# A change to a kernel

A Trainium2 kernel in raw Bass. Each change is traced through the code before it is run; then its result is given, and at the end why.

## The inputs

From the reference program:

~~~python
D_MODEL = 2048
BATCH = 1
SEQ = 512
DEPTH = 2
DEC_BATCH = 1
DEC_SEQ = 32
PAST_LEN = 1024
CHUNK = 64
N_META = 16
N_A_LAYERS = DEPTH // 2
N_B_LAYERS = DEPTH - N_A_LAYERS
DN_HEAD_DIM = 128
DN_QK_HEADS = D_MODEL // 128
DN_V_HEADS = 2 * DN_QK_HEADS
DN_QK_W = DN_QK_HEADS * DN_HEAD_DIM
DN_V_W = DN_V_HEADS * DN_HEAD_DIM
CONV_W = 4
CONV_DIM = 2 * DN_QK_W + DN_V_W
DN_IN = CONV_DIM + DN_V_W + 2 * DN_V_HEADS
FX_HEAD_DIM = 128
FX_HEADS = D_MODEL // FX_HEAD_DIM
FX_W = FX_HEADS * FX_HEAD_DIM
FX_Q_BLOCK = 128
KV_IN = 2 * FX_W + FX_HEADS
EPS = 1e-6
kernel_name = 'yoco_deltanet_fox_stream_step'
_drawn_inputs = setup_inputs
def setup_inputs(seed: int = 0) -> dict:
    key = jax.random.key(seed)
    ks = jax.random.split(key, 24)
    f32 = jnp.float32
    def nrm(k, shape, scale):
        return jax.random.normal(k, shape, f32) * scale
    dt = jnp.exp(jax.random.uniform(ks[12], (N_A_LAYERS, DN_V_HEADS), f32,
                                    math.log(1e-3), math.log(1e-1)))
    return {
        'x_prompt': nrm(ks[0], (BATCH, SEQ, D_MODEL), 1.0),
        'x_sample': nrm(ks[1], (DEC_BATCH, DEC_SEQ, D_MODEL), 1.0),
        'cache_k': nrm(ks[2], (DEC_BATCH, PAST_LEN, FX_HEADS, FX_HEAD_DIM), 1.0),
        'cache_v': nrm(ks[3], (DEC_BATCH, PAST_LEN, FX_HEADS, FX_HEAD_DIM), 1.0),
        'cache_logf': jax.nn.log_sigmoid(2.5 + nrm(ks[4], (DEC_BATCH, PAST_LEN, FX_HEADS), 1.0)),
        'state_delta': nrm(ks[5], (N_A_LAYERS, DEC_BATCH, DN_V_HEADS, DN_HEAD_DIM, DN_HEAD_DIM),
                           DN_HEAD_DIM ** -0.5),
        'state_conv': nrm(ks[6], (N_A_LAYERS, DEC_BATCH, CONV_W - 1, CONV_DIM), 1.0),
        'meta_tokens': nrm(ks[7], (N_META, D_MODEL), 1.0),
        'a_norm_g': 1.0 + nrm(ks[8], (N_A_LAYERS, D_MODEL), 0.02),
        'a_w_in': nrm(ks[9], (N_A_LAYERS, D_MODEL, DN_IN), D_MODEL ** -0.5),
        'a_conv_w': nrm(ks[10], (N_A_LAYERS, CONV_W, CONV_DIM), CONV_W ** -0.5),
        'a_a_log': jnp.log(jax.random.uniform(ks[11], (N_A_LAYERS, DN_V_HEADS), f32, 1.0, 16.0)),
        'a_dt_bias': dt + jnp.log(-jnp.expm1(-dt)),
        'a_out_norm_g': 1.0 + nrm(ks[13], (N_A_LAYERS, DN_HEAD_DIM), 0.02),
        'a_w_out': nrm(ks[14], (N_A_LAYERS, DN_V_W, D_MODEL), DN_V_W ** -0.5),
        'kv_norm_g': 1.0 + nrm(ks[15], (D_MODEL,), 0.02),
        'kv_w': nrm(ks[16], (D_MODEL, KV_IN), D_MODEL ** -0.5),
        'kv_f_bias': jax.random.uniform(ks[17], (FX_HEADS,), f32, 1.0, 4.0),
        'kv_k_norm_g': 1.0 + nrm(ks[18], (FX_HEAD_DIM,), 0.02),
        'b_norm_g': 1.0 + nrm(ks[19], (N_B_LAYERS, D_MODEL), 0.02),
        'b_w_in': nrm(ks[20], (N_B_LAYERS, D_MODEL, 2 * FX_W), D_MODEL ** -0.5),
        'b_q_norm_g': 1.0 + nrm(ks[21], (N_B_LAYERS, FX_HEAD_DIM), 0.02),
        'b_w_out': nrm(ks[22], (N_B_LAYERS, FX_W, D_MODEL), FX_W ** -0.5),
    }
def setup_inputs(seed=0):
    import zlib
    import numpy as np
    out = dict(_drawn_inputs(seed))
    spreads = {}
    factors = {'cache_logf': 3.528,
     'a_out_norm_g': 5.21,
     'kv_norm_g': 2.737,
     'kv_k_norm_g': 3.001,
     'b_norm_g': 8.0,
     'b_q_norm_g': 8.0}
    for name, (base, spread) in spreads.items():
        noise = np.random.default_rng([zlib.crc32(name.encode()), seed]).standard_normal(out[name].shape)
        drawn = base * np.exp(spread * noise) if base else spread * noise
        out[name] = __import__('jax').numpy.asarray(drawn.astype(out[name].dtype))
    for name, factor in factors.items():
        out[name] = (out[name] * factor).astype(out[name].dtype)
    return out
~~~

## The kernel

This version passes the check below. Parts that the changes do not touch are left out, as marked.

~~~python
from contextlib import ExitStack
import concourse.bass as bass
from concourse import mybir
ALU = mybir.AluOpType
ACT = mybir.ActivationFunctionType
AX = mybir.AxisListType
F32 = mybir.dt.float32
F32R = mybir.dt.float32r
P = 128
D = 2048
KT = D // P
N_META = 16
SEQ = 512
PROMPT = N_META + SEQ
SAMPLE = 32
NTOK = PROMPT + SAMPLE
HALF = NTOK // 2
PAST = 1024
EPS = 1e-6
HD = 128
PAIRS = 16
VH = 2 * PAIRS
CONV_W = 4
CONV_TILES = 4 * PAIRS
CONV_DIM = CONV_TILES * P
V_W = VH * HD
OFF_K, OFF_V, OFF_Z, OFF_B = D, 2 * D, CONV_DIM, CONV_DIM + V_W
C = 64
UNITS = 10
# ... lines 30 to 43 left out
FH = 16
GH = FH
# ... lines 46 to 51 stand in the diff
SKEW = 0
# ... lines 53 to 76 left out
class Order:
    def __init__(self, steps, ahead, subs):
        self.steps = steps
        self.subs = subs
        self.ahead = ahead
        self.index, self.count = {}, {}
        for s in steps:
# ... lines 84 to 99 stand in the diff
                return self.p == 0
            if s[0] == "load" and s[1] >= self.order.subs:
                return self.front and self.split
            if s[0] in ("scale", "split") and s[1] < 2:
                return self.fixed and self.p == 0
            if s[0] in ("scale", "split") and s[1] >= self.order.subs:
                return self.front and self.split
            return self.has(s[0])
        return [s for s in self.order.steps if runs(s)]
    def turns_before(self, kind):
        if kind in ("osplit", "part"):
            return 0
        return self.p if kind in self.order.ahead else self.p - 1
class Signal:
    def __init__(self, sem, kind, per=1):
        self.sem, self.kind, self.per = sem, kind, per
# ... lines 116 to 118 left out
        value = (turn.turns_before(self.kind) - ago) * each + i * self.per + (self.per if n is None else n)
        return None if turn.fixed and value <= 0 else (self.sem, value)
class Solved:
    def __init__(self, sem):
        self.sem = sem
    def after(self, turn, n=FS_OPS, ago=0):
        return self.sem, FS_OPS * (turn.p - 1 - ago) + n
class Bank:
    def __init__(self, taken):
        self.taken = taken
# ... lines 129 to 137 left out
        before = [s for s in turn.before.steps if s[0] in turn.order.ahead or not (turn.fixed and turn.p == 1)]
# ... lines 139 to 143 left out
    return bass.AP(tensor=scratch.tensor, offset=0, ap=[[P, P], [UNIT_STEP, UNITS], [1, P]])
def half_units(scratch, h):
    return bass.AP(tensor=scratch.tensor, offset=C * h * (P + 1), ap=[[P, C], [UNIT_STEP, UNITS], [1, C]])
def diagonal_blocks(scratch):
    return bass.AP(tensor=scratch.tensor, offset=0, ap=[[BLOCK_STEP, BLOCKS16], [P, B16], [1, B16]])
class Semaphores:
    def __init__(self, nc):
        self.nc, self.held = nc, []
    def semaphore(self, name):
        self.held.append(self.nc.alloc_semaphore(name=name))
# ... lines 154 to 162 left out
PAIR_PLACES = {
# ... lines 164 to 200 left out
LAST_PAIR_PLACES = {
# ... lines 202 to 245 left out
    for kind, at in places.items():
# ... lines 247 to 249 left out
def pair_order(places):
# ... lines 251 to 254 left out
        "load": [(n,) for n in range(SUBS + RAW_RING)], "split": [(n,) for n in range(SUBS + 2)], "evac": tiles, "tap": [(t, w) for t in range(4) for w in range(CONV_W)],
# ... lines 256 to 262 left out
    return place(places, arguments, SUBS * KSUB, set(list(arguments)[:list(arguments).index("tab")]), SUBS)
def batch(b, l=0):
# ... lines 265 to 277 stand in the diff
        rows = sb("rows", [P, 2, D])
# ... lines 279 to 281 left out
        wab = sb("wab", [P, KT, 2 * VH])
        gate_in = sb("gate_in", [64, 2])
        sq = sb("sq", [P, 2, NTOK])
        xn = sb("xn", [P, 2, NTOK])
# ... lines 286 to 288 left out
        gat = sb("gat", [64, 4, NTOK])
# ... lines 290 to 294 left out
        glast_in = sb("glast_in", [64, UNITS, VH])
# ... lines 296 to 306 left out
        rooted = sem("rooted")
# ... lines 308 to 310 left out
        low = sem("low")
        ab_step = sem("ab_step")
        gate_a = sem("gate_a")
        gate_v = sem("gate_v")
# ... lines 315 to 320 stand in the diff
        tiles = [(P, [(io["meta_tokens"], 0, N_META, 0), (x_p, 0, P - N_META, N_META)])]
        tiles += [(P, [(x_p, P * i - N_META, P, 0)]) for i in range(1, 4)]
# ... lines 323 to 328 stand in the diff
                sp.dma_start(vec_rows[16 * n:16 * n + 16, :], src.rearrange("(k p) -> k p", p=P)).then_inc(small_in, 16)
# ... lines 330 to 338 left out
            sp.dma_start(gate_in[32:64, 0:1], io["a_a_log"].rearrange("l h -> h l")).then_inc(small_in, 16)
            sp.dma_start(gate_in[32:64, 1:2], io["a_dt_bias"].rearrange("l h -> h l")).then_inc(small_in, 16)
            for i, (_, parts) in enumerate(tiles):
                if i >= 2:
                    sp.wait_ge(turned, 2 + 4 * (i - 1))
                for n, (src, r0, nr, at) in enumerate(parts):
                    d = sp.dma_start(rows[at:at + nr, i % 2, :], src[r0:r0 + nr, :])
                    d.then_inc(row_in[i % 2], 16)
# ... lines 347 to 359 stand in the diff
            pe.wait_ge(small_in, SMALL)
            nc.tensor.transpose(banks[6][:, 0:51], vec_rows[:, :], ident[0:51, 0:51])
# ... lines 362 to 379 left out
            for k in range(KT):
                pe.wait_ge(squared, k + 1)
                for h in range(2):
# ... lines 383 to 405 stand in the diff
            act.wait_ge(turned, 2)
            nc.scalar.activation(keep["vec"][:], banks[6][:, 0:51], ACT.Copy)
            nc.scalar.activation(keep["hist"][:].rearrange("p w t -> p (w t)"), banks[6][:, 64:256], ACT.Copy)
            nc.scalar.activation(keep["cw"][:].rearrange("p w t -> p (w t)"), banks[7][:, 0:256], ACT.Copy,
                                 scale=0.5).then_inc(took_small, 1)
            col = 0
            for i, (nr, _) in enumerate(tiles):
                for q in (0, 2):
                    act.wait_ge(turned, 2 + 4 * i + q + 1)
                    nc.scalar.activation(hT[:, 4 * q:4 * q + 4, col:col + nr],
# ... lines 416 to 424 stand in the diff
            act.wait_ge(summed, KT)
            act.wait_ge(gate_v, 1)
            for h in range(2):
                m = nc.scalar.activation(rt[:, h * HALF:(h + 1) * HALF], banks[4 + h][:, 0:HALF], ACT.Sqrt,
                                         bias=eps[:, 0:1], scale=1.0 / D)
            m.then_inc(rooted, 1)
# ... lines 431 to 454 stand in the diff
        @block.vector
        def _(dve):
            def low_part(k):
                dve.wait_ge(high, k + 1)
                nc.vector.tensor_tensor(xl[:, k, :], xn[:, k % 2, :], xh[:, k, :].bitcast(F32),
                                        ALU.subtract).then_inc(low, 1)
            nc.vector.memset(eps[:], EPS).then_inc(gate_v, 1)
            col = 0
            for i, (nr, _) in enumerate(tiles):
                for q in (1, 3):
                    dve.wait_ge(turned, 2 + 4 * i + q + 1)
                    nc.vector.tensor_copy(hT[:, 4 * q:4 * q + 4, col:col + nr],
                                          banks[q].rearrange("p (k t) -> p k t", k=4)[:, :, 0:nr]).then_inc(took_v, 1)
                col += nr
            nc.vector.memset(GT[:], 0.0)
            nc.vector.memset(scan[32:64, :], 1.0).then_inc(ones_set, 1)
# ... lines 471 to 476 stand in the diff
            dve.wait_ge(inverted, 1)
            dve.wait_ge(took_a, 10)
            for k in range(KT):
                if k >= 2:
                    dve.wait_ge(high, k - 1)
                    dve.wait_ge(low, k - 1)
                    dve.wait_ge(ab_step, k - 1)
                nc.vector.scalar_tensor_tensor(out=xn[:, k % 2, :], in0=hT[:, k, :], scalar=keep["vec"][:, k:k + 1],
# ... lines 485 to 490 stand in the diff
            nc.vector.tensor_scalar(b[:, 1, :], b[:, 0, :], 1.0, None, ALU.add).then_inc(gate_v, 1)
# ... lines 492 to 505 left out
# ... lines 506 to 521 stand in the diff
                nc.vector.tensor_copy(Gs[r, 0], G[r, 1 - h])
                nc.vector.tensor_copy(Gs[r, 3], gl[r, h])
# ... lines 524 to 526 left out
            nc.vector.tensor_tensor(Gs[:, 2], Gs[:, 3], tabs[:, :, 0:10], ALU.subtract).then_inc(gate_v, 1)
# ... lines 528 to 532 left out
def delta_layer(nc, top, io, keep, scratch):
    order, last_order = pair_order(PAIR_PLACES), pair_order({**PAIR_PLACES, **LAST_PAIR_PLACES})
    with ExitStack() as ctx:
        def sb(name, shape, dt=F32):
            return ctx.enter_context(nc.sbuf_tensor(name, shape, dt))
        def sem(name):
# ... lines 539 to 553 stand in the diff
        cqk = sb("cqk", [P, 2, NPAD])
        cv = sb("cv", [P, UNITS, 2, C])
# ... lines 556 to 588 left out
        w_in = [sem(f"w_in{i}") for i in range(RAW_RING)]
        hi_made, lo_made, sub_used = sem("hi_made"), sem("lo_made"), sem("sub_used")
# ... lines 591 to 600 left out
        rooted = signal("rooted2", "root")
# ... lines 602 to 627 left out
        bank_e = [
# ... lines 629 to 632 left out
            Bank({"kkq": (lambda g: g % 2 == 1, kkq_took), "knat": (lambda g: g % 2 == 0, kc_made),
                  "vnat": (lambda g: g % 2 == 1, bv_made), "inv2": (lambda b, l: True, t_made),
# ... lines 635 to 641 stand in the diff
            body(Turn(order, PAIRS - 1))
            body(Turn(last_order, PAIRS, front=False, before=order, early=True))
# ... lines 644 to 650 left out
        def _(sp):
            w = io["a_w_in"].rearrange("l (k p) n -> p (l k) n", p=P)
            w_out = io["a_w_out"].rearrange("l (k p) n -> p (l k) n", p=P)
            def body(turn):
                for step in turn.steps():
                    what, *a = step
                    if what == "load":
                        p, n = turn.p + a[0] // SUBS, a[0] % SUBS
# ... lines 659 to 666 stand in the diff
                                     ).then_inc(w_in[n % RAW_RING], 16)
                    elif what == "oload":
                        k, = a
                        if k == 0:
# ... lines 671 to 673 left out
                            sp.wait_ge(o_out.sem, 16 * min(EARLY_K // 2, PAIRS - 1))
# ... lines 675 to 719 left out
        def _(pe):
# ... lines 721 to 723 left out
            def body(turn):
                p = turn.p
                for step in turn.steps():
                    what, *a = step
                    if what == "kstep":
# ... lines 729 to 735 stand in the diff
                            wait(pe, o_lo.after(turn, KSUB * n + k))
# ... lines 737 to 835 left out
        def _(act):
            def body(turn):
                p = turn.p
                again = not (turn.fixed and p == 1)
                for step in turn.steps():
# ... lines 841 to 855 stand in the diff
# ... lines 856 to 858 left out
                    elif what == "evac":
# ... lines 860 to 866 stand in the diff
                        nc.scalar.activation(x[:, HIST:HIST + HALF], b[0][:, 0:HALF], ACT.Copy)
# ... lines 868 to 870 left out
                        nc.scalar.activation(x[:, SAMP0:SAMP0 + HIST], hist[:, :, bass.ds(tile, 1)].rearrange("p w t -> p (w t)"),
                                             ACT.Copy).then_inc(xp_made.sem, 1)
# ... lines 873 to 882 left out
                    elif what == "root":
                        t, = a
                        wait(act, sumsq.after(turn, t))
                        for e in range(2):
                            m = nc.scalar.activation(root[:, e * NPAD // 2:(e + 1) * NPAD // 2], E[e][:, 0:NPAD // 2],
                                                     ACT.Sqrt, bias=eps[:, 0:1])
# ... lines 889 to 895 stand in the diff
                            m = nc.scalar.activation(zt[:, h * HALF:(h + 1) * HALF], b[h][:, 0:HALF], ACT.Tanh, scale=0.5)
# ... lines 897 to 969 left out
        def _(dve):
# ... lines 971 to 973 left out
            def body(turn):
                p = turn.p
                again = not (turn.fixed and p == 1)
                for step in turn.steps():
# ... lines 978 to 984 stand in the diff
# ... lines 985 to 988 left out
# ... lines 989 to 995 stand in the diff
                            s = slice(e * HALF, (e + 1) * HALF)
# ... lines 997 to 1213 left out
def project_back(nc, top, io, keep, tag, plan, o_dram, w, residual, held=0, out=None):
    raw_ring, split_ring, o_ring = 4, 2, 4
# ... lines 1216 to 1219 left out
    done = [sum(final[:i]) for i in range(len(plan) + 1)]
# ... lines 1221 to 1223 left out
    with ExitStack() as ctx:
        def sb(name, shape, dt=F32):
# ... lines 1226 to 1239 stand in the diff
        rows = sb("rows", [P, 4, P])
        rows_s = sb("rows_s", [SAMPLE, P])
        eps = sb("eps", [P, 1])
        w_in = [sem(f"w_in{i}") for i in range(raw_ring)]
# ... lines 1244 to 1246 left out
        o_hi, o_lo, hi_made, lo_made, sub_used = (sem(x) for x in ("o_hi", "o_lo", "hi_made", "lo_made", "sub_used"))
        x_hi, x_lo = sem("x_hi"), sem("x_lo")
        h_made, squared, summed, turned, copied = (sem(x) for x in ("h_made", "squared", "summed", "turned", "copied"))
        rooted, start, rows_out = sem("rooted"), sem("start"), sem("rows_out")
# ... lines 1251 to 1260 left out
        def _(sp):
            def part(g):
                if g >= len(subs):
                    return
# ... lines 1265 to 1271 stand in the diff
                for n, _ in enumerate(js):
                    for k in o_tiles(first[i] + n):
                        at = k - held
                        if at >= o_ring:
                            sp.wait_ge(o_lo, at - o_ring + 1)
                        sp.dma_start(o_raw[:, at % o_ring, used], o_dram[k][:, used]).then_inc(o_in[at % o_ring], 16)
# ... lines 1278 to 1324 left out
        def _(act):
            def split(g):
                if g >= len(subs):
                    return
# ... lines 1329 to 1335 stand in the diff
                for n, _ in enumerate(js):
                    g = first[i] + n
                    for k in o_tiles(g):
                        at = k - held
                        act.wait_ge(o_in[at % o_ring], 16 * (at // o_ring + 1))
                        nc.scalar.activation(oh[:, at, used], o_raw[:, at % o_ring, used], ACT.Copy).then_inc(o_hi, 1)
# ... lines 1342 to 1368 left out
            else:
                act.wait_ge(rows_out, 32 * KT)
        @block.vector
        def _(dve):
            nc.vector.memset(eps[:], EPS).then_inc(start, 1)
            def split(g):
# ... lines 1375 to 1381 stand in the diff
                m = plan[i][0]
                nc.vector.tensor_tensor(keep["xl"][:, m], h[:, i % 2], keep["xh"][:, m].bitcast(F32), ALU.subtract).then_inc(x_lo, 1)
# ... lines 1384 to 1417 left out
BLOCKS = SEQ // P + 1
# ... lines 1419 to 1429 left out
HEAD_PLACES = {
# ... lines 1431 to 1451 left out
LAST_HEAD_PLACES = {
# ... lines 1453 to 1477 left out
def attention_layer(nc, top, io, keep, scratch):
    order, last_order = head_order(HEAD_PLACES), head_order({**HEAD_PLACES, **LAST_HEAD_PLACES})
    raw_ring, split_ring = 4, 2
    with ExitStack() as ctx:
        def sb(name, shape, dt=F32):
            return ctx.enter_context(nc.sbuf_tensor("b_" + name, shape, dt))
        def sem(name):
# ... lines 1485 to 1498 stand in the diff
        zt, znew, zs = sb("zt", [P, NTOK]), sb("znew", [P, NTOK]), sb("zs", [P, NTOK])
# ... lines 1500 to 1511 left out
        r, fcol = keep["r"], keep["fcol"]
# ... lines 1513 to 1524 left out
        w_in = [sem(f"w_in{i}") for i in range(raw_ring)]
        scaled, hi_made, lo_made, sub_used, start = (sem(x) for x in ("scaled", "hi_made", "lo_made", "sub_used", "start"))
# ... lines 1527 to 1531 left out
        rooted, inverted = signal("rooted", "root"), signal("inverted", "recip")
# ... lines 1533 to 1571 left out
        def _(sp):
            kv = io["kv_w"].rearrange("(k p) n -> p k n", p=P)
            wb = io["b_w_in"].rearrange("l (k p) n -> p (l k) n", p=P)
            def body(turn):
                if not turn.front:
                    return
                p = turn.p
                sources = [(kv, P * p), (kv, D + P * p), (wb, P * p), (wb, D + P * p)]
                for n in range(SUBS_B):
                    if not (turn.fixed and SUBS_B * p + n < raw_ring):
# ... lines 1582 to 1588 stand in the diff
                        sp.dma_start(fb[:], io["kv_f_bias"].rearrange("(h o) -> h o", o=1)).then_inc(small, 16)
                        sp.dma_start(cl_rows, io["cache_logf"].rearrange("b (c p) h -> p (b c) h", p=P)).then_inc(small, 16)
                if turn.fixed and p == 0:
                    gates_out()
# ... lines 1593 to 1730 left out
        def _(act):
# ... lines 1732 to 1745 left out
            def body(turn):
                p = turn.p
                again = not (turn.fixed and p == 1)
                for step in turn.steps():
# ... lines 1750 to 1752 left out
                    if what == "split":
                        n, = a
# ... lines 1755 to 1761 stand in the diff
# ... lines 1762 to 1764 left out
                    elif what == "tanh":
                        wait(act, raw_made.after(turn, 3))
                        wait(act, gate.after(turn, ago=1))
                        nc.scalar.activation(zt[:, N_META:], raw[:, 3, N_META:], ACT.Tanh, scale=0.5).then_inc(z_tanh.sem, 1)
# ... lines 1769 to 1846 left out
        def _(dve):
# ... lines 1848 to 1885 left out
            def body(turn):
                p = turn.p
                again = not (turn.fixed and p == 1)
                for step in turn.steps():
# ... lines 1890 to 1897 left out
                    if what == "scale":
# ... lines 1899 to 1910 stand in the diff
                        dve.wait_ge(sub_used, SUBS_B * p + 2 * t + 2)
# ... lines 1912 to 1944 left out
                        nc.vector.tensor_copy(fq[:, None, :], keep["fcol"][:, bass.ds(p - 1, 1), :]).then_inc(kq_made.sem, 1)
# ... lines 1946 to 1991 left out
def trunk(nc, io):
    with ExitStack() as top:
        def sb(name, shape, dt=F32):
            return top.enter_context(nc.sbuf_tensor(name, shape, dt))
# ... lines 1996 to 1998 left out
# ... lines 1999 to 2005 stand in the diff
        io["h1"] = dram("h1", (KT, P, NTOK))
        sems = Semaphores(nc)
        w_out = [io[n].rearrange("l (k p) n -> p (l k) n", p=P) for n in ("a_w_out", "b_w_out")]
        with ExitStack() as part:
            for n in ("xh", "xl"):
                keep[n] = part.enter_context(nc.sbuf_tensor(n, [P, KT, NTOK], F32R))
            with ExitStack() as first:
                keep["tabs"] = first.enter_context(nc.sbuf_tensor("tabs", [P, PAIRS, 70], F32))
# ... lines 2014 to 2029 left out
    io = {n[3:]: nc.dram_tensor(n, a.shape, F32, kind="ExternalInput").ap() for n, a in arrays.items()}
    for n, shape in OUTPUTS:
        io[n] = nc.dram_tensor("out_" + n, shape, F32, kind="ExternalOutput").ap()
# ... lines 2033 to 2035 left out
~~~

## The check

Each version is built for the chip and then run in the instruction-level simulator with its race detector on. The run must end, and the outputs must be finite and agree with the reference within bounds. A version can fail by a data race, a semaphore race, a deadlock, NaN or inf, wrong values, a read of memory that it has not written, or a refusal by the build. The simulator fills memory that was never written with NaN and refuses most reads of bytes that still belong to an earlier tile. The race detector takes semaphore waits and drains, with what follows from them, as order. Queue order serves between TensorE's matmuls and transposes, except in the row-tile case below; on another engine it does not order a compute instruction's write after an earlier compute instruction's read, whatever the distance. It also counts as data races, when nothing orders them, two engines on one PSUM bank and 32-partition quadrant, reads included; two matmuls from different row tiles of one tiling mode into one bank and quadrant; and two Pool instructions in which different Q7 cores both read or both write the same 16 partitions, the cores being counted from each operand's start partition. A wait on an engine's compute instruction covers its earlier compute instructions. Most reads of SBUF or PSUM bytes last written under another tensor's name are refused, padding included.

## Change 1, to the kernel above

~~~diff
--- before.py
+++ after.py
@@ -46,6 +46,7 @@
 KSUB = 8
 SUBS = 12
 RAW_RING, SPLIT_RING = 3, 2
+AHEAD_LOADS, AHEAD_SPLITS, AHEAD_SUBS = 7, 5, 4
 EARLY_K = 2 * KSUB
 EARLY = SUBS // 2
 O_SLOTS = 4
@@ -84,16 +85,19 @@
             self.index[s] = self.count.get(s[0], 0)
             self.count[s[0]] = self.index[s] + 1
 class Turn:
-    def __init__(self, order, p, front=True, behind=True, split=True, before=None, early=False):
+    def __init__(self, order, p, front=True, behind=True, split=True, before=None, early=False, done=(0, 0, 0)):
         self.order, self.p, self.front, self.behind, self.split, self.early = order, p, front, behind, split, early
         self.before = before or order
         self.fixed = isinstance(p, int)
+        self.done = dict(zip(("load", "split", "kstep"), done))
     def has(self, kind):
         if kind in ("kstep", "load", "split"):
             return self.front or self.early
         return self.front if kind in self.order.ahead else self.behind
     def steps(self):
         def runs(s):
+            if s[0] in self.done and s[1] < self.done[s[0]]:
+                return False
             if self.early and s[0] in ("load", "split"):
                 return (RAW_RING if s[0] == "load" else SPLIT_RING) <= s[1] < self.order.subs
             if s[0] == "load" and s[1] < RAW_RING:
@@ -265,13 +269,16 @@
     return list(range(5 * b, 5 * b + 5 if (b, l) != (1, LEVELS - 1) else TAIL))
 def group(g):
     return list(range(4 * g, min(4 * g + 4, UNITS)))
+def wait_from(engine, signal, value):
+    if value > 0:
+        engine.wait_ge(signal, value)
 def norm_and_gates(nc, top, io, keep, scratch):
     with ExitStack() as ctx:
         def sb(name, shape, dt=F32):
             return ctx.enter_context(nc.sbuf_tensor(name, shape, dt))
         def sem(name):
             return top.semaphore(name)
-        banks = [ctx.enter_context(nc.psum_tensor(f"p1_bank{i}", [P, 512], F32)) for i in range(8)]
+        banks = keep["main"] + [ctx.enter_context(nc.psum_tensor(f"p1_bank{i}", [P, 512], F32)) for i in range(4, 8)]
         const, xh, xl = keep["const"], keep["xh"], keep["xl"]
         ident, ones = const["ident"], const["ones"]
         hT = sb("hT", [P, KT, NTOK])
@@ -315,6 +322,9 @@
         gate_p = sem("gate_p")
         ones_set = sem("ones_set")
         stored = sem("p1_stored")
+        w_raw, w_hi, w_lo = keep["w_raw"], keep["w_hi"], keep["w_lo"]
+        w_in = [sem(f"p1_w_in{i}") for i in range(RAW_RING)]
+        w_high, w_low, sub_used = sem("p1_w_high"), sem("p1_w_low"), sem("p1_sub_used")
         block = ctx.enter_context(nc.Block())
         x_p = io["x_prompt"].rearrange("b t d -> (b t) d")
         x_s = io["x_sample"].rearrange("b t d -> (b t) d")
@@ -323,6 +333,13 @@
         tiles += [(N_META + SAMPLE, [(x_p, SEQ - N_META, N_META, 0), (x_s, 0, SAMPLE, N_META)])]
         @block.sync
         def _(sp):
+            w = io["a_w_in"].rearrange("l (k p) n -> p (l k) n", p=P)
+            def load_w(g):
+                if g >= RAW_RING:
+                    sp.wait_ge(w_low, g - RAW_RING + 1)
+                column = (0, OFF_K, OFF_V, OFF_V + P)[g // 2]
+                k0 = KSUB * (g % 2)
+                sp.dma_start(w_raw[:, g % RAW_RING], w[:, k0:k0 + KSUB, column:column + P]).then_inc(w_in[g % RAW_RING], 16)
             sp.dma_start(keep["const_all"][:], io["consts"]).then_inc(small_in, 16)
             for n, name in enumerate(("a_norm_g", "kv_norm_g", "b_norm_g")):
                 src = io[name] if name == "kv_norm_g" else io[name].rearrange("l d -> (l d)")
@@ -347,13 +364,20 @@
                 if i == 0:
                     sp.dma_start(wab[:], io["a_w_in"].rearrange("l (k p) n -> p (l k) n", p=P)[:, :, OFF_B:OFF_B + 2 * VH]
                                  ).then_inc(wab_in, 16)
+            for g in range(RAW_RING):
+                load_w(g)
             sp.wait_ge(took_a, 10)
             sp.wait_ge(took_v, 10)
             sp.dma_start(scratch["h0"].rearrange("k p t -> p k t"), hT[:]).then_inc(stored, 16)
+            for g in range(RAW_RING, AHEAD_LOADS - 1):
+                load_w(g)
             sp.wait_ge(gate_v, 9)
             sp.dma_start(scratch["G"], GT[32:64, :]).then_inc(stored, 16)
             sp.dma_start(scratch["beta"], BT[:]).then_inc(stored, 16)
+            load_w(AHEAD_LOADS - 1)
             sp.wait_ge(stored, 48)
+            for i in range(RAW_RING):
+                sp.wait_ge(w_in[i], 16 * len(range(i, AHEAD_LOADS, RAW_RING)))
         SMALL = 13 * 16
         @block.tensor
         def _(pe):
@@ -383,23 +407,41 @@
                     m = nc.tensor.matmul(banks[4 + h][:, 0:HALF], ones[:, :], sq[:, k % 2, h * HALF:(h + 1) * HALF],
                                          start=(k == 0), stop=(k == KT - 1))
                 m.then_inc(summed, 1)
+            def product(n, k):
+                if k == 0:
+                    pe.wait_ge(w_low, n + 1)
+                at = KSUB * (n % 2) + k
+                pe.wait_ge(low, at + 1)
+                for wt, x in ((w_hi, xh), (w_hi, xl), (w_lo, xh)):
+                    for h in range(2):
+                        m = nc.tensor.matmul(banks[2 * (n // 2) + h][:, 0:HALF], wt[:, n % SPLIT_RING, k, :], x[:, at, h * HALF:(h + 1) * HALF],
+                                             start=(at == 0 and wt is w_hi and x is xh), stop=(at == KT - 1 and wt is w_lo))
+                if k == KSUB - 1:
+                    m.then_inc(sub_used, 1)
             pe.wait_ge(took_a, 10)
             pe.wait_ge(took_v, 10)
             pe.wait_ge(wab_in, 16)
+            pe.wait_ge(rooted, 1)
             for k in range(KT):
                 pe.wait_ge(normed, k + 1)
+                if k:
+                    product(*divmod(k - 1, KSUB))
                 for h in range(2):
-                    m = nc.tensor.matmul(banks[h][0:64, 0:HALF], wab[:, k, :], xn[:, k % 2, h * HALF:(h + 1) * HALF],
+                    m = nc.tensor.matmul(banks[4 + h][0:64, 0:HALF], wab[:, k, :], xn[:, k % 2, h * HALF:(h + 1) * HALF],
                                          start=(k == 0), stop=(k == KT - 1))
                 m.then_inc(ab_step, 1)
+            product(1, KSUB - 1)
+            for n in range(2, AHEAD_SUBS):
+                for k in range(KSUB):
+                    product(n, k)
             pe.wait_ge(gate_v, 10)
             pe.wait_ge(took_small, 1)
             for u in range(UNITS):
-                for r, b in ((slice(32, 64), 2), (slice(0, 32), 3)):
+                for r, b in ((slice(32, 64), 6), (slice(0, 32), 7)):
                     m = nc.tensor.transpose(banks[b][:, 32 * u:32 * u + 32], twice[r, u].rearrange("h c t -> h (c t)"),
                                             ident[r, r])
             m.then_inc(gate_p, 1)
-            nc.tensor.matmul(banks[6][:, 0:32 * UNITS], ones[32:64, :], glast_in[32:64].rearrange("h u g -> h (u g)"),
+            nc.tensor.matmul(banks[4][:, 0:32 * UNITS], ones[32:64, :], glast_in[32:64].rearrange("h u g -> h (u g)"),
                              start=True, stop=True).then_inc(gate_p, 1)
         @block.scalar
         def _(act):
@@ -416,9 +458,16 @@
                                          banks[q].rearrange("p (k t) -> p k t", k=4)[:, :, 0:nr],
                                          ACT.Copy).then_inc(took_a, 1)
                 col += nr
+            def high_w(n):
+                act.wait_ge(w_in[n % RAW_RING], 16 * (n // RAW_RING + 1))
+                if n >= SPLIT_RING:
+                    act.wait_ge(sub_used, n - SPLIT_RING + 1)
+                nc.scalar.activation(w_hi[:, n % SPLIT_RING], w_raw[:, n % RAW_RING], ACT.Copy).then_inc(w_high, 1)
             act.wait_ge(took_v, 10)
             act.wait_ge(took_a, 10)
             for k in range(KT):
+                if k in (8, 12):
+                    high_w(k // 4 - 2)
                 if k >= 2:
                     act.wait_ge(summed, k - 1)
                 nc.scalar.activation(sq[:, k % 2, :], hT[:, k, :], ACT.Square).then_inc(squared, 1)
@@ -431,24 +480,28 @@
             for k in range(KT):
                 act.wait_ge(normed, k + 1)
                 nc.scalar.activation(xh[:, k, :], xn[:, k % 2, :], ACT.Copy).then_inc(high, 1)
+                if k == KSUB + 4:
+                    high_w(2)
             act.wait_ge(ab_step, KT)
             for h in range(2):
                 s = slice(h * HALF, (h + 1) * HALF)
-                nc.scalar.activation(gat[0:32, 0, s], banks[h][0:32, 0:HALF], ACT.Exp, scale=-1.0)
-                nc.scalar.activation(gat[32:64, 0, s], banks[h][32:64, 0:HALF], ACT.Identity, bias=gate_in[32:64, 1:2])
-                m = nc.scalar.activation(gat[32:64, 1, s], banks[h][32:64, 0:HALF], ACT.Abs, bias=gate_in[32:64, 1:2])
+                nc.scalar.activation(gat[0:32, 0, s], banks[4 + h][0:32, 0:HALF], ACT.Exp, scale=-1.0)
+                nc.scalar.activation(gat[32:64, 0, s], banks[4 + h][32:64, 0:HALF], ACT.Identity, bias=gate_in[32:64, 1:2])
+                m = nc.scalar.activation(gat[32:64, 1, s], banks[4 + h][32:64, 0:HALF], ACT.Abs, bias=gate_in[32:64, 1:2])
             m.then_inc(gate_a, 1)
             act.wait_ge(gate_a, 1)
             nc.scalar.activation(gat[32:64, 2, :], gat[32:64, 1, :], ACT.Exp, scale=-1.0).then_inc(gate_a, 1)
+            high_w(3)
             nc.scalar.activation(decay_rate[32:64, :], gate_in[32:64, 0:1], ACT.Exp).then_inc(gate_a, 1)
             act.wait_ge(gate_a, 2)
             nc.scalar.activation(gat[32:64, 3, :], gat[32:64, 2, :], ACT.Ln, bias=1.0).then_inc(gate_a, 1)
+            high_w(4)
             act.wait_ge(gate_v, 12)
             nc.scalar.activation(Gs[:, 1], tabs[:, :, 0:10], ACT.Exp)
             nc.scalar.activation(tabs[:, :, 40:50], Gs[:, 0], ACT.Exp)
             nc.scalar.activation(tabs[:, :, 20:30], Gs[:, 2], ACT.Exp).then_inc(gate_a, 1)
             act.wait_ge(gate_p, 2)
-            glast = banks[6][:, 0:32 * UNITS].rearrange("p (u q h) -> p h q u", q=PAIRS, h=2)
+            glast = banks[4][:, 0:32 * UNITS].rearrange("p (u q h) -> p h q u", q=PAIRS, h=2)
             for h in range(2):
                 m = nc.scalar.activation(tabs[:, :, 50 + 10 * h:60 + 10 * h], glast[:, h], ACT.Exp)
             m.then_inc(gate_a, 1)
@@ -471,6 +524,12 @@
             dve.wait_ge(ones_set, 1)
             nc.vector.memset(scan[32:64].rearrange("h (u c) -> h u c", c=C)[:, :, 0:1], 0.0)
             nc.vector.memset(BT[:], 0.0).then_inc(gate_v, 1)
+            def low_w(n):
+                dve.wait_ge(w_high, n + 1)
+                nc.vector.tensor_tensor(w_lo[:, n % SPLIT_RING], w_raw[:, n % RAW_RING], w_hi[:, n % SPLIT_RING].bitcast(F32),
+                                        ALU.subtract).then_inc(w_low, 1)
+            low_w(0)
+            low_w(1)
             dve.wait_ge(rooted, 1)
             nc.vector.reciprocal(rb[:], rt[:]).then_inc(inverted, 1)
             dve.wait_ge(took_small, 1)
@@ -485,6 +544,8 @@
                                                in1=rb[:], op0=ALU.mult, op1=ALU.mult).then_inc(normed, 1)
                 if k:
                     low_part(k - 1)
+                if k == KT - 1:
+                    low_w(2)
             low_part(KT - 1)
             dve.wait_ge(gate_a, 1)
             b = gat[0:32]
@@ -506,16 +567,18 @@
             dve.wait_ge(gate_v, 7)
             nc.vector.tensor_tensor_scan(GT[32:64, :], scan[32:64, :], GT[32:64, :], 0.0,
                                          ALU.mult, ALU.add).then_inc(gate_v, 2)
+            low_w(3)
             dve.wait_ge(gate_v, 9)
             for r, x in ((slice(32, 64), GT), (slice(0, 32), BT)):
                 nc.vector.tensor_copy(twice[r], x[r].rearrange("h (u c) -> h u c", c=C)[:, :, None, :].broadcast_to([32, UNITS, 2, C]))
             last = GT[32:64].rearrange("h (u c) -> h u c", c=C)[:, :, C - 1:C].broadcast_to([32, UNITS, VH])
             nc.vector.tensor_tensor(glast_in[32:64], last, ident[32:64, None, 32:64].broadcast_to([32, UNITS, VH]),
                                     ALU.mult).then_inc(gate_v, 1)
+            low_w(4)
             dve.wait_ge(gate_p, 2)
-            G = banks[2][:, 0:32 * UNITS].rearrange("p (u q h) -> p h q u", q=PAIRS, h=2)
-            Bt = banks[3][:, 0:32 * UNITS].rearrange("p (u q h) -> p h q u", q=PAIRS, h=2)
-            gl = banks[6][:, 0:32 * UNITS].rearrange("p (u q h) -> p h q u", q=PAIRS, h=2)
+            G = banks[6][:, 0:32 * UNITS].rearrange("p (u q h) -> p h q u", q=PAIRS, h=2)
+            Bt = banks[7][:, 0:32 * UNITS].rearrange("p (u q h) -> p h q u", q=PAIRS, h=2)
+            gl = banks[4][:, 0:32 * UNITS].rearrange("p (u q h) -> p h q u", q=PAIRS, h=2)
             for h in range(2):
                 r = slice(64 * h, 64 * h + 64)
                 nc.vector.tensor_copy(tabs[r, :, 0:10], G[r, h])
@@ -539,15 +602,13 @@
             return top.semaphore(name)
         def signal(name, kind, per=1):
             return Signal(sem(name), kind, per)
-        main = [ctx.enter_context(nc.psum_tensor(f"main{i}", [P, 512], F32)) for i in range(4)]
+        main = keep["main"]
         E = [ctx.enter_context(nc.psum_tensor(f"E{i}", [P, 512], F32)) for i in range(2)]
         F = [ctx.enter_context(nc.psum_tensor(f"F{i}", [P, 512], F32)) for i in range(2)]
         const, xh, xl, tabs = keep["const"], keep["xh"], keep["xl"], keep["tabs"]
         ident, ones = const["ident"], const["ones"]
         vec, cw, hist = keep["vec"], keep["cw"], keep["hist"]
-        w_raw = sb("w_raw", [P, RAW_RING, KSUB, P])
-        w_hi = sb("w_hi", [P, SPLIT_RING, KSUB, P], F32R)
-        w_lo = sb("w_lo", [P, SPLIT_RING, KSUB, P], F32R)
+        w_raw, w_hi, w_lo = keep["w_raw"], keep["w_hi"], keep["w_lo"]
         xp = sb("xp", [P, 2, NPAD + 8])
         y = sb("y", [P, NPAD])
         th = sb("th", [P, NPAD])
@@ -635,7 +696,7 @@
                   "otr": (lambda g: g % 2 == 1, o_gated), "sumsq": (lambda t: True, rooted)}),
         ]
         def turns(engine, body):
-            body(Turn(order, 0, behind=False))
+            body(Turn(order, 0, behind=False, done=(AHEAD_LOADS, AHEAD_SPLITS, AHEAD_SUBS)))
             body(Turn(order, 1))
             for p in range(2, PAIRS - 1):
                 body(Turn(order, p))
@@ -659,8 +720,7 @@
                         column = [P * p, OFF_K + P * p, OFF_V + 2 * P * p, OFF_V + 2 * P * p + P,
                                   OFF_Z + 2 * P * p, OFF_Z + 2 * P * p + P]
                         g = SUBS * turn.p + a[0]
-                        if g >= RAW_RING:
-                            sp.wait_ge(lo_made, g - RAW_RING + 1)
+                        wait_from(sp, lo_made, g - RAW_RING + 1 - AHEAD_SPLITS)
                         k0 = KSUB * (n % 2)
                         src, at = (w, column[n // 2]) if p < PAIRS else (w_out, P * (n // 2))
                         sp.dma_start(w_raw[:, n % RAW_RING], src[:, k0:k0 + KSUB, bass.ds(at, P)]
@@ -729,7 +789,7 @@
                         n, k = a
                         t = n // 2
                         if k == 0:
-                            pe.wait_ge(lo_made, SUBS * p + n + 1)
+                            wait_from(pe, lo_made, SUBS * p + n + 1 - AHEAD_SPLITS)
                             if n % 2 == 0 and not (turn.fixed and p == 0 and t < 2):
                                 wait(pe, z_made.after(turn, 4 + t, ago=1) if t < 2 else (part_made if turn.early else xp_made).after(turn, t - 2))
                         if turn.early and n < 2:
@@ -841,15 +901,15 @@
                     what, *a = step
                     if what == "split":
                         n, = a
-                        act.wait_ge(w_in[n % RAW_RING], 16 * (SUBS // RAW_RING * p + n // RAW_RING + 1))
-                        if not (turn.fixed and SUBS * p + n < SPLIT_RING):
-                            act.wait_ge(sub_used, SUBS * p + n - SPLIT_RING + 1)
+                        ahead = len(range(n % RAW_RING, AHEAD_LOADS, RAW_RING))
+                        wait_from(act, w_in[n % RAW_RING], 16 * (SUBS // RAW_RING * p + n // RAW_RING + 1 - ahead))
+                        wait_from(act, sub_used, SUBS * p + n - SPLIT_RING + 1 - AHEAD_SUBS)
                         nc.scalar.activation(w_hi[:, n % SPLIT_RING], w_raw[:, n % RAW_RING], ACT.Copy
                                              ).then_inc(hi_made, 1)
                     elif what == "osplit":
                         k, = a
                         if k == 0:
-                            act.wait_ge(sub_used, SUBS * PAIRS)
+                            act.wait_ge(sub_used, SUBS * PAIRS - AHEAD_SUBS)
                         act.wait_ge(o_in[k % O_SLOTS], 16 * (k // O_SLOTS + 1))
                         nc.scalar.activation(xh[:, k], o_slots[k % O_SLOTS], ACT.Copy).then_inc(o_hi.sem, 1)
                     elif what == "part":
@@ -860,7 +920,7 @@
                         t, = a
                         if t == 0 and turn.fixed and turn.p == 0:
                             act.wait_ge(ready, 1)
-                        act.wait_ge(sub_used, SUBS * p + 2 * t + 2)
+                        wait_from(act, sub_used, SUBS * p + 2 * t + 2 - AHEAD_SUBS)
                         wait(act, kept.after(turn, t, back=2))
                         b = main[2 * (t % 2):2 * (t % 2) + 2]
                         x = xp[:, t % 2]
@@ -889,7 +949,7 @@
                         m.then_inc(rooted.sem, 1)
                     elif what == "zevac":
                         t, = a
-                        act.wait_ge(sub_used, SUBS * p + 2 * t + 2)
+                        wait_from(act, sub_used, SUBS * p + 2 * t + 2 - AHEAD_SUBS)
                         wait(act, z_made.after(turn, 4) if t == 5 else silu.after(turn, 3))
                         b = main[2 * (t % 2):2 * (t % 2) + 2]
                         for h in range(2):
@@ -978,7 +1038,7 @@
                     what, *a = step
                     if what == "split":
                         n, = a
-                        dve.wait_ge(hi_made, SUBS * p + n + 1)
+                        wait_from(dve, hi_made, SUBS * p + n + 1 - AHEAD_SPLITS)
                         nc.vector.tensor_tensor(w_lo[:, n % SPLIT_RING], w_raw[:, n % RAW_RING],
                                                 w_hi[:, n % SPLIT_RING].bitcast(F32), ALU.subtract).then_inc(lo_made, 1)
                     elif what == "osplit":
@@ -989,7 +1049,7 @@
                     elif what == "part":
                         m, = a
                         dve.wait_ge(res_in[m % 2], 16 * (m // 2 + 1))
-                        dve.wait_ge(sub_used, SUBS * PAIRS + 2 * m + 2)
+                        dve.wait_ge(sub_used, SUBS * PAIRS + 2 * m + 2 - AHEAD_SUBS)
                         if m >= 2:
                             dve.wait_ge(part_out[m % 2], 16 * (m // 2))
                         for e in range(2):
@@ -1226,14 +1286,13 @@
             return ctx.enter_context(nc.sbuf_tensor(tag + name, shape, dt))
         def sem(name):
             return top.semaphore(tag + name)
-        main = [ctx.enter_context(nc.psum_tensor(f"{tag}main{i}", [P, 512], F32)) for i in range(4)]
+        main = keep["main"]
         E = [ctx.enter_context(nc.psum_tensor(f"{tag}E{i}", [P, 512], F32)) for i in range(2)]
         ident, ones = keep["const"]["ident"], keep["const"]["ones"]
         oh, ol = sb("oh", [P, kt - held, NTOK], F32R), sb("ol", [P, kt - held, NTOK], F32R)
         o_raw = sb("o_raw", [P, o_ring, NTOK])
-        w_raw = sb("w_raw", [P, raw_ring, KSUB, P])
-        w_hi = sb("w_hi", [P, split_ring, KSUB, P], F32R)
-        w_lo = sb("w_lo", [P, split_ring, KSUB, P], F32R)
+        w_hi, w_lo = keep["w_hi"], keep["w_lo"]
+        w_raw = [keep["w_raw"][:, i] for i in range(RAW_RING)] + [sb("w_more", [P, KSUB, P])[:]]
         res = sb("res", [P, 2, NTOK])
         h = sb("h", [P, 2, NTOK])
         sq = sb("sq", [P, NTOK])
@@ -1265,7 +1324,7 @@
                 m, j = subs[g]
                 if g >= raw_ring:
                     sp.wait_ge(lo_made, g - raw_ring + 1)
-                sp.dma_start(w_raw[:, g % raw_ring], w[:, KSUB * j:KSUB * (j + 1), P * m:P * m + P]).then_inc(w_in[g % raw_ring], 16)
+                sp.dma_start(w_raw[g % raw_ring], w[:, KSUB * j:KSUB * (j + 1), P * m:P * m + P]).then_inc(w_in[g % raw_ring], 16)
             for g in range(split_ring):
                 part(g)
             for i, (m, js) in enumerate(plan):
@@ -1329,7 +1388,7 @@
                 act.wait_ge(w_in[g % raw_ring], 16 * (g // raw_ring + 1))
                 if g >= split_ring:
                     act.wait_ge(sub_used, g - split_ring + 1)
-                nc.scalar.activation(w_hi[:, g % split_ring], w_raw[:, g % raw_ring], ACT.Copy).then_inc(hi_made, 1)
+                nc.scalar.activation(w_hi[:, g % split_ring], w_raw[g % raw_ring], ACT.Copy).then_inc(hi_made, 1)
             for g in range(split_ring):
                 split(g)
             for i, (m, js) in enumerate(plan):
@@ -1375,7 +1434,7 @@
                 if g >= len(subs):
                     return
                 dve.wait_ge(hi_made, g + 1)
-                nc.vector.tensor_tensor(w_lo[:, g % split_ring], w_raw[:, g % raw_ring],
+                nc.vector.tensor_tensor(w_lo[:, g % split_ring], w_raw[g % raw_ring],
                                         w_hi[:, g % split_ring].bitcast(F32), ALU.subtract).then_inc(lo_made, 1)
             def low_part(i):
                 dve.wait_ge(x_hi, done[i] + 1)
@@ -1485,14 +1544,13 @@
             return top.semaphore("b_" + name)
         def signal(name, kind, per=1):
             return Signal(sem(name), kind, per)
-        main = [ctx.enter_context(nc.psum_tensor(f"b_main{i}", [P, 512], F32)) for i in range(4)]
+        main = keep["main"]
         E = [ctx.enter_context(nc.psum_tensor(f"b_E{i}", [P, 512], F32)) for i in range(2)]
         F = [ctx.enter_context(nc.psum_tensor(f"b_F{i}", [P, 512], F32)) for i in range(2)]
         const, vec, xh, xl = keep["const"], keep["vec"], keep["xh"], keep["xl"]
         ident, ones, causal = const["ident"], const["ones"], const["causal"]
-        w_raw = sb("w_raw", [P, raw_ring, KSUB, P])
-        w_hi = sb("w_hi", [P, split_ring, KSUB, P], F32R)
-        w_lo = sb("w_lo", [P, split_ring, KSUB, P], F32R)
+        w_hi, w_lo = keep["w_hi"], keep["w_lo"]
+        w_raw = [keep["w_raw"][:, i] for i in range(RAW_RING)] + [sb("w_more", [P, KSUB, P])[:]]
         raw = sb("raw", [P, 4, NTOK])
         sq, root, rr = sb("sq", [P, NTOK]), sb("root", [P, NTOK]), sb("rr", [P, 2, NTOK])
         kT, qT = sb("kT", [P, NTOK]), sb("qT", [P, NTOK])
@@ -1582,7 +1640,7 @@
                         sp.wait_ge(lo_made, SUBS_B * p + n - raw_ring + 1)
                     w, column = sources[n // 2]
                     k0 = KSUB * (n % 2)
-                    sp.dma_start(w_raw[:, n % raw_ring], w[:, k0:k0 + KSUB, bass.ds(column, P)]
+                    sp.dma_start(w_raw[n % raw_ring], w[:, k0:k0 + KSUB, bass.ds(column, P)]
                                  ).then_inc(w_in[n % raw_ring], 16)
                     if turn.fixed and p == 0 and n == 0:
                         sp.dma_start(wf, kv[:, :, 2 * D:2 * D + GH]).then_inc(small, 16)
@@ -1755,7 +1813,7 @@
                         act.wait_ge(scaled, SUBS_B * p + n + 1)
                         if not (turn.fixed and SUBS_B * p + n < split_ring):
                             act.wait_ge(sub_used, SUBS_B * p + n - split_ring + 1)
-                        nc.scalar.activation(w_hi[:, n % split_ring], w_raw[:, n % raw_ring], ACT.Copy).then_inc(hi_made, 1)
+                        nc.scalar.activation(w_hi[:, n % split_ring], w_raw[n % raw_ring], ACT.Copy).then_inc(hi_made, 1)
                     elif what == "square":
                         t, = a
                         wait(act, raw_made.after(turn, t))
@@ -1899,12 +1957,12 @@
                         n, = a
                         dve.wait_ge(w_in[n % raw_ring], 16 * (SUBS_B // raw_ring * p + n // raw_ring + 1))
                         g0 = (16 if n % SUBS_B < 4 else 32) + KSUB * (n % 2)
-                        nc.vector.tensor_tensor(w_raw[:, n % raw_ring], w_raw[:, n % raw_ring],
+                        nc.vector.tensor_tensor(w_raw[n % raw_ring], w_raw[n % raw_ring],
                                                 vec[:, g0:g0 + KSUB, None].broadcast_to([P, KSUB, P]), ALU.mult).then_inc(scaled, 1)
                     elif what == "split":
                         n, = a
                         dve.wait_ge(hi_made, SUBS_B * p + n + 1)
-                        nc.vector.tensor_tensor(w_lo[:, n % split_ring], w_raw[:, n % raw_ring],
+                        nc.vector.tensor_tensor(w_lo[:, n % split_ring], w_raw[n % raw_ring],
                                                 w_hi[:, n % split_ring].bitcast(F32), ALU.subtract).then_inc(lo_made, 1)
                     elif what == "evac":
                         t, = a
@@ -1999,7 +2057,9 @@
         keep = {"const_all": const_all, "const": {n: const_all[:, lo:hi] for n, (lo, hi) in CONST.items()},
                 "vec": sb("vec", [P, 51]), "hist": sb("hist", [P, HIST, CONV_TILES]),
                 "cw": sb("cw", [P, CONV_W, CONV_TILES]), "cout": sb("cout", [P, 2, HIST, CONV_TILES]),
-                "fcol": sb("fcol", [P, FH, BLOCKS])}
+                "fcol": sb("fcol", [P, FH, BLOCKS]), "w_raw": sb("w_raw", [P, RAW_RING, KSUB, P]),
+                "w_hi": sb("w_hi", [P, SPLIT_RING, KSUB, P], F32R), "w_lo": sb("w_lo", [P, SPLIT_RING, KSUB, P], F32R)}
+        keep["main"] = [top.enter_context(nc.psum_tensor(f"main{i}", [P, 512], F32)) for i in range(4)]
         scratch = {"h0": dram("h0", (KT, P, NTOK)), "G": dram("G", (VH, NPAD)), "beta": dram("beta", (VH, NPAD)),
                    "o": dram("o", (VH, P, NTOK)), "FP": dram("FP", (FH, PROMPT)), "FS": dram("FS", (FH, PAST + SAMPLE)),
                    "fo": dram("fo", (FH, P, NTOK)), **{n: dram(n, (UNITS, UNIT_STEP)) for n in ("M", "X", "XT")}}
~~~

### Trace

1. The diff in order.
- Constants: `AHEAD_LOADS, AHEAD_SPLITS, AHEAD_SUBS = 7, 5, 4`.
- `Turn`: `done` drops load, split and kstep steps below a count. `wait_from` skips waits of value 0 or less.
- `norm_and_gates`: banks 0 to 3 become `keep["main"]`. Semaphores `p1_w_in0..2`, `p1_w_high`, `p1_w_low` and `p1_sub_used` are new. SP loads 7 weight blocks, ACT and DVE split 5, PE multiplies 4. The gate products move to banks 4 and 5, the twice-transposes to 6 and 7, glast to 4.
- `delta_layer`: shared `main`, `w_raw`, `w_hi`, `w_lo`; turn 0 gets `done`; waits on `lo_made`, `hi_made`, `w_in` and `sub_used` are lowered.
- `project_back` and `attention_layer`: shared rings, with `w_raw` a list of three shared slots plus `w_more`.
- `trunk`: allocates the rings and `main` at the top.

2. Space. The later layers replace a 16384-byte raw ring and two 8192-byte split rings by 28672 shared bytes plus 4096, so they do not grow, and delta had exactly 28672. Phase 1 grows by 28672. Its printed buffers: shared rings 28672, vec/hist/cw/cout/fcol 3852, xh and xl 71680, tabs 4480, hT 35840, rows 16384, wab 4096, gate_in 8, sq and xn 8960, gat 8960, glast_in 1280; together 184212. The Trainium skill's SBUF page gives about 208 KiB usable, leaving about 28,600 for the constants, rt, rb, GT, BT, scan, twice, Gs and the small rows, whose lines are left out. The full total cannot be formed. PSUM is 4 + 4 banks in phase 1 and 4 + 2 + 2 in delta, which is exactly eight.

3. SP in phase 1. Loads 0, 1, 2 go to slots 0, 1, 2 without a wait, into untouched bytes. Load 3 reuses slot 0 after `w_low` 1, load 4 after 2, load 5 after 3, load 6 after 4. Does `w_low` cover ACT's read of the slot? `low_w` begins with `dve.wait_ge(w_high, n + 1)`, so yes. Each reuse follows a wait on that slot's earlier `w_in`, so two DMAs never fill one count together. The closing waits are 48, 32, 32 for loads {0,3,6}, {1,4}, {2,5}, so all seven have landed before the block ends.

4. Split rings in phase 1. `high_w(2)` overwrites `w_hi` slot 0 after `sub_used` 1, incremented by the last matmul of product(0,7). That product waited for `w_low` 1, hence DVE's read of the same slot is also covered. `high_w(3)` needs `sub_used` 2, `high_w(4)` needs 3. `low_w` follows through `w_high`. No split buffer is overwritten early.

5. Can the in-order engines block each other?
- ACT at k=8 and 12 of the square loop waits only for loads 0 and 1; DVE's `low_w(0)` and `low_w(1)` need only that and stand before `rooted`. Neither PE's sums nor ACT's squares need DVE there.
- PE at k=1 issues product(0,0), needing `low` 1; DVE gives it after normed 2, needing ACT's `high` 1. DVE at k=3 needs `ab_step` 2, issued after that product. No cycle.
- ACT's `high_w(2)` after xh(12) needs product(0,7), issued at PE k=8 and needing low 8. Normed 9 and low 8 precede normed 13. It closes, and DVE at k=15 finds `w_high` 3.

6. The tail of phase 1. `high_w(3)` sits after the Exp that raises `gate_a`, needing load 3 and product(1,7); the latter needs low 16, and DVE issues `low_part(KT - 1)` before `dve.wait_ge(gate_a, 1)`. Product 2 needs `w_low` 3, already given. `high_w(4)` needs product(2,7) and load 4, which stands before SP's `gate_v` 9 wait. `low_w(3)` follows the scan's increment; product 3 needs `w_low` 4, then PE waits `gate_v` 10, and DVE raises that after `low_w(3)`. SP's load 6 also needs only `w_low` 4. `low_w(4)` waits for ACT's `high_w(4)`, which is before ACT's `gate_v` 12. Acyclic.

7. PSUM in phase 1. Banks 0 to 3 held hT transposes, read under `took_a` and `took_v`; PE waits for 10 of each before any product. Banks 4 and 5 held the sums read for `rt`: the added `pe.wait_ge(rooted, 1)` frees them. Glast overwrites bank 4 after `gate_v` 10, which DVE reaches after `gate_a`, raised after ACT's reads of the gate products. Banks 6 and 7 held the vector, history and conv transposes, released by `took_small`. Could ACT and DVE read bank 4 together? ACT reads glast after `gate_v` 12; the increment after DVE's `Gs[:, 2]`, which follows the copies of `gl`, is the printed last one. The two row tiles of `twice` go to different banks, and glast's row tile has bank 4 to itself, ordered from the full-array products by the semaphores named.

8. What the products compute. Product n uses banks `2 * (n // 2) + h`: 0 and 1 for n=0,1, then 2 and 3. Start is set only at `at == 0` for hi times xh, n=0 and n=2; the accumulation then runs over 16 tiles. Interleaved gate matmuls use banks 4 and 5, so their first matmul clears other bits: the Trainium skill's PSUM page limits a clear to one bank. Columns (0, OFF_K, OFF_V, OFF_V + P) match delta's list at p=0. Delta's evac reads `main[2 * (t % 2)]`, columns 0:HALF, the same place and now the same tensor name.

9. Delta's handover. Loads resume at 7: the wait is g - 7, so 0 for load 7, whose slot 1 held load 4, split in phase 1. Load 8 needs `lo_made` 1, the split of block 5 in slot 2: right. Split 5: ahead is 2, value 16*(0+1+1-2)=0; its load landed in step 3. Split 6: 2+1-3=0. Split 7: 2+1-2=1, delta's first load on slot 1. Split 12: 4+1-3=2, and loads 9 and 12 are the first two on slot 0. Split 5's `sub_used` value is 0 (product 3 is done); split 6's is 1, kstep 4: right. DVE for split 5 waits `hi_made` 1. Kstep 4 waits 0, its split done; kstep 5 waits 1.

10. Evacuations. t=0 gives -2 and t=1 gives 0; both tiles were multiplied earlier. t=2 gives 2, after ksteps 4 and 5. Middle trip p=8, t=0: 96+2-4=94; earlier pairs give 92, plus two. Last: `SUBS * PAIRS - AHEAD_SUBS` = 188 and the part waits shift alike. Is `value > 0` asked of a run-time register? `for p in range(2, PAIRS - 1)` makes p an integer. `done` defaults to zeros, so other turns keep their steps; Signal counts come from `Order`, not from the dropped steps. Other uses of these counters in left-out lines cannot be checked.

11. Between blocks. Delta without waits reads `main` and slots finished in phase 1, and overwrites some of them. These lean on the end of `nc.Block()`, on which the reuse of SBUF and PSUM by successive layers rests too. DMA completion is not left to it, since SP waits for every load.

12. Later layers. Slot `g % 4` is a shared slot for 0 to 2 and `w_more` for 3, each [P, KSUB, P]; every printed access drops the leading `:`. A load writes each slot under its own name before its first split. `w_hi` and `w_lo` keep two slots, equal to `split_ring`. Unprinted uses cannot be checked.

13. Weighing. No data hazard, cycle or wrong count was found. The riskiest new access is delta's unguarded use of blocks 5 and 6 and of the four main banks, closed by SP's final `w_in` waits and the block end. The remaining doubt is phase 1's SBUF total, with about 28,600 bytes left for unprinted buffers, and counters in unseen lines. The forecast is a pass.

Verdict before the run: it passes the check (chance of passing: 80 in 100).

### Result

The version passed the check. It also gave the right result on a Trainium2 chip.

## Why change 1 passed

A near version read memory that it had not written, or went out of bounds:

~~~text
RuntimeError: Attempt to read data for psum tensor main0 (id: 9) accessed memory that's potentially conflicting with
  - p1_bank0 (line 281, 
~~~

From that version to this one:

~~~diff
--- before.py
+++ after.py
@@ -279,5 +279,5 @@
         def sem(name):
             return top.semaphore(name)
-        banks = [ctx.enter_context(nc.psum_tensor(f"p1_bank{i}", [P, 512], F32)) for i in range(8)]
+        banks = keep["main"] + [ctx.enter_context(nc.psum_tensor(f"p1_bank{i}", [P, 512], F32)) for i in range(4, 8)]
         const, xh, xl = keep["const"], keep["xh"], keep["xl"]
         ident, ones = const["ident"], const["ones"]
@@ -603,5 +603,5 @@
         def signal(name, kind, per=1):
             return Signal(sem(name), kind, per)
-        main = [ctx.enter_context(nc.psum_tensor(f"main{i}", [P, 512], F32)) for i in range(4)]
+        main = keep["main"]
         E = [ctx.enter_context(nc.psum_tensor(f"E{i}", [P, 512], F32)) for i in range(2)]
         F = [ctx.enter_context(nc.psum_tensor(f"F{i}", [P, 512], F32)) for i in range(2)]
@@ -1287,5 +1287,5 @@
         def sem(name):
             return top.semaphore(tag + name)
-        main = [ctx.enter_context(nc.psum_tensor(f"{tag}main{i}", [P, 512], F32)) for i in range(4)]
+        main = keep["main"]
         E = [ctx.enter_context(nc.psum_tensor(f"{tag}E{i}", [P, 512], F32)) for i in range(2)]
         ident, ones = keep["const"]["ident"], keep["const"]["ones"]
@@ -1545,5 +1545,5 @@
         def signal(name, kind, per=1):
             return Signal(sem(name), kind, per)
-        main = [ctx.enter_context(nc.psum_tensor(f"b_main{i}", [P, 512], F32)) for i in range(4)]
+        main = keep["main"]
         E = [ctx.enter_context(nc.psum_tensor(f"b_E{i}", [P, 512], F32)) for i in range(2)]
         F = [ctx.enter_context(nc.psum_tensor(f"b_F{i}", [P, 512], F32)) for i in range(2)]
@@ -2060,4 +2060,5 @@
                 "fcol": sb("fcol", [P, FH, BLOCKS]), "w_raw": sb("w_raw", [P, RAW_RING, KSUB, P]),
                 "w_hi": sb("w_hi", [P, SPLIT_RING, KSUB, P], F32R), "w_lo": sb("w_lo", [P, SPLIT_RING, KSUB, P], F32R)}
+        keep["main"] = [top.enter_context(nc.psum_tensor(f"main{i}", [P, 512], F32)) for i in range(4)]
         scratch = {"h0": dram("h0", (KT, P, NTOK)), "G": dram("G", (VH, NPAD)), "beta": dram("beta", (VH, NPAD)),
                    "o": dram("o", (VH, P, NTOK)), "FP": dram("FP", (FH, PROMPT)), "FS": dram("FS", (FH, PAST + SAMPLE)),
~~~

Turn 0 of delta drops ksteps 0 to 3 through `done`, so its first two evacuations read `main[2 * (t % 2)]` before delta has multiplied anything into those banks. The values were put there by `product` in `norm_and_gates`, in `banks[2 * (n // 2) + h]`. The place that could most easily break is the name under which those bytes were written. It is kept right by `banks = keep["main"] + ...`, `main = keep["main"]` in delta, and the single top-level allocation of `keep["main"]`.

The near version allocated `p1_bank0` to `p1_bank7` in phase 1 and a fresh `main0` to `main3` in delta. Its message says that a read of `main0` meets memory conflicting with `p1_bank0`. The reading instruction is not named; likely it is the evacuation of tile 0, whose banks delta had not written. The deciding rule comes from the check: most reads of bytes last written under another tensor's name are refused.

The rest holds by the shifted counts. After 7 loads, 5 splits and 4 products, load 8 waits for `lo_made` 1, split 6 for `sub_used` 1 and kstep 5 for `lo_made` 1. SP's closing `w_in` waits of 48, 32 and 32 cover every early load. What the near version would give on a chip: not run.

The trace in hindsight. The forecast was right. Step 8 decided it: the products land in the banks that delta evacuates, "now the same tensor name", which is what the near version lacked. Step 13 ranks the main banks as the risk but credits the `w_in` waits and the block end, leaving the shared name out. Step 11 rested on a guess about the end of `nc.Block()`; steps 2, 7, 10 and 12 had parts on left-out lines: the phase 1 buffers, the `gate_v` increments between 10 and 12, and other uses of the counters and rings. The pass settles that phase 1 fits in SBUF and that the handover is accepted in the simulator; the separate chip run gave the right result.

To carry over. When one layer's matmul results are left in PSUM for the next layer to read, check that both layers use the same tensor object, not a fresh allocation that happens to take the same bank. Then check that every wait in the later layer on its own new semaphores for such work (here loads, splits and products) has its count lowered by the work already done.
